# A change to a kernel

A Trainium2 kernel in raw Bass. Each change is traced through the code before it is run; then its result is given, and at the end why.

## The inputs

From the reference program:

~~~python
D_MODEL = 2048
BATCH = 1
SEQ = 256
DEPTH = 2
CHUNK = 64
EPS = 1e-6
NEG = -1e30
CONV_K = 4
HD_A = 128
W_A = D_MODEL // 2
H_A = W_A // HD_A
LOOKBACK = 8
BAND = (LOOKBACK + 1) * CHUNK
REL_MAX = 256
H_B = 4
W_B = D_MODEL // 2
HD_B = W_B // H_B
FORGET_BIAS = 3.0
W_C = D_MODEL // 2
N_BLK_C = 8
BLK_C = W_C // N_BLK_C
C_RG = 8.0
HD_D = 128
W_D = D_MODEL // 2
H_D = W_D // HD_D
EV_SIZES = (W_A, W_A, W_A, W_A, W_B, W_B, W_B, W_B, W_B, 2 * H_B)
OD_SIZES = (W_C, W_C, W_D, W_D, W_D, W_D, H_D, H_D)
EV_IN = sum(EV_SIZES)
OD_IN = sum(OD_SIZES)
W_EV = W_A + W_B
W_OD = W_C + W_D
N_EVEN = (DEPTH + 1) // 2
N_ODD = DEPTH // 2
HEAD_DIM = 128
ROPE_THETA = 10000.0
NORM_EPS = 1e-6
A_HEADS = 8
A_WIDTH = A_HEADS * HEAD_DIM
DIL_CONFIGS = ((128, 1), (512, 4), (2048, 16))
B_HEADS = 4
B_VDIM = 2 * HEAD_DIM
B_WIDTH = B_HEADS * B_VDIM
Q_BLOCK = 128
C_HEADS = D_MODEL // HEAD_DIM
C_WIDTH = C_HEADS * HEAD_DIM
MOBA_BLOCK = 256
MOBA_TOPK = 3
MOBA_Q_CHUNK = 16
def setup_inputs(seed=0):
    out = dict(first_inputs(seed))
    for name, value in second_inputs(seed + 1).items():
        if name != "x":
            out[name + "_2"] = value
    return out
def setup_inputs(seed=0):
    import zlib
    import numpy as np
    out = dict(_drawn_inputs(seed))
    spreads = {}
    factors = {'ev_qn_gain': 8.0,
     'ev_kn_gain': 8.0,
     'ev_rel_bias': 4.407,
     'od_conv_c_b': 3.769,
     'od_gate_b': 5.857,
     'od_onorm': 3.052,
     'norm_ab_2': 5.453,
     'subln_ab_2': 8.0,
     'norm_c_2': 8.0,
     'final_norm_2': 2.839}
    for name, (base, spread) in spreads.items():
        noise = np.random.default_rng([zlib.crc32(name.encode()), seed]).standard_normal(out[name].shape)
        drawn = base * np.exp(spread * noise) if base else spread * noise
        out[name] = jnp.asarray(drawn.astype(out[name].dtype))
    for name, factor in factors.items():
        out[name] = (out[name] * factor).astype(out[name].dtype)
    return out
~~~

## The kernel

This version passes the check below. Parts that the changes do not touch are left out, as marked.

~~~python
from contextlib import ExitStack
import concourse.bass as bass
from concourse import mybir
import numpy as np
from collections import namedtuple
from itertools import accumulate, cycle
F32 = mybir.dt.float32
F32R = mybir.dt.float32r
ALU = mybir.AluOpType
ACT = mybir.ActivationFunctionType
AX = mybir.AxisListType.X
D = 2048
# ... lines 13 to 15 left out
NRAW = 8
NHL = 6
LOOK = 5
TAIL = 4
WARM = 3
EARLY = 3
CONST = ["ident", "ones", "triu", "masku", "causal", "cos", "sin", "dilated"]
CWIDTH = {"ident": 128, "ones": 128, "triu": 128, "masku": 128, "causal": 384, "dilated": 384,
# ... lines 24 to 30 stand in the diff
    for name, w in parts:
        out[name] = (at, w)
        at += w
    return out, at
COFF, CW = offsets([(n, CWIDTH[n]) for n in CONST])
VOFF, VW = offsets(VEC)
ROFF, RW = offsets(ROW)
def constants():
# ... lines 39 to 45 left out
    def packed(m):
        return np.concatenate([m[:128, :128], m[128:, :]], axis=1).astype(np.float32)
    c["causal"] = packed(np.where(k <= q, 0.0, NEG))
    n = np.zeros((256, 256))
    for window, dil in ((128, 1), (512, 4), (2048, 16)):
        n += (k <= q) & ((q - k) % dil == 0) & (q - k <= window)
    c["dilated"] = packed(np.where(n > 0, np.log(np.maximum(n, 1)), NEG))
    inv = (np.float32(1.0) / np.power(np.float32(10000.0), np.arange(0, 128, 2, dtype=np.float32) / np.float32(128)))
    ang = (np.arange(256, dtype=np.float32)[:, None] * inv.astype(np.float32)[None, :]).astype(np.float32)
    c["cos"] = np.concatenate([np.cos(ang), np.cos(ang)], axis=1).T
# ... lines 56 to 61 stand in the diff
SUMMED = (("qd", 0), ("kd", 0), ("xc", 0), ("xc", 1))
def job_list():
    jobs = []
    def both(layer, name, w, c0, mode, kind):
        for b in range(2):
            jobs.append(Job(layer, name, b, w, c0 + 512 * b, 512, mode, kind, (0, 1, 2, 3)))
    def wide(layer, name, w, c0, kind, part=(0, 1, 2, 3)):
        for i in part:
            jobs.append(Job(layer, name, i, w, c0 + 256 * i, 256, "wide", kind, (0, 1, 2, 3)))
    def out(layer, w, order):
        for b in range(4):
            jobs.append(Job(layer, "out", b, w, 512 * b, 512, "tok", "add", order))
    w = "ev_w_in"
# ... lines 75 to 82 stand in the diff
    both(0, "ob", w, 7168, "tok", "gate")
    both(0, "zb", w, 8192, "tok", "gate")
    out(0, "ev_w_out", (2, 3, 0, 1))
    w = "od_w_in"
    for b in range(2):
        for name, c0 in (("qd", 2048), ("kd", 3072), ("vd", 4096)):
            if (name, b) in SUMMED:
                wide(1, name + "s", w, c0, "sum", (2 * b, 2 * b + 1))
# ... lines 91 to 98 left out
    for layer, w, wo, at in ((2, "w_in_ab_2", "w_out_ab_2", ((3072, 4096, 5120, 7168), (0, 1024, 2048, 6144))),
                             (3, "w_in_c_2", "w_out_c_2", ((1024, 3072, 5120, 7168), (0, 2048, 4096, 6144)))):
# ... lines 101 to 111 left out
def piece_list(jobs):
    pieces = []
    for j, J in enumerate(jobs):
# ... lines 115 to 123 left out
        if J.name == "out" and J.b == 1:
            b0, b1 = pieces[-16:-8], pieces[-8:]
            pieces[-16:] = [p for i in range(0, 8, 2) for p in b0[i:i + 2] + b1[i:i + 2]]
    return pieces
def program(nc, I, out):
    ctx = ExitStack()
    with ctx:
        def sb(name, cols, dt=F32, where=ctx):
            return where.enter_context(nc.sbuf_tensor(name, [128, cols], dt))
        def sem(name):
            return ctx.enter_context(nc.semaphore(name))
# ... lines 135 to 141 stand in the diff
        with ExitStack() as first:
            RAW = [sb(f"RAW{i}", 1024, F32, first) for i in range(NRAW)]
        WL = [sb(f"WL{i}", 1024, F32R) for i in range(NRAW)]
        WH = [sb(f"WH{i}", 1024, F32R) for i in range(NHL)]
        SC = sb("SC", 4096)
        C = sb("C", CW)
        ZC = sb("ZC", 1024)
        S5 = sb("S5", 2048)
        S6 = sb("S6", 2048)
# ... lines 151 to 154 left out
        S = [S0, S1, S2, S3, S4, S5, S6]
        ACC = [ctx.enter_context(nc.psum_tensor(f"ACC{i}", [128, 1024], F32)) for i in range(2)]
        PM = [ctx.enter_context(nc.psum_tensor(f"PM{i}", [128, 512], F32)) for i in range(4)]
# ... lines 158 to 160 left out
        def vec(name, a=0, b=None):
            o, w = VOFF[name]
            return VC[:, o + a:o + (w if b is None else b)]
        def row(name):
            o, w = ROFF[name]
            return RB[:, o:o + w]
        def two(x):
            return x.rearrange("p (t c) -> p t c", t=2)
        def tok(i):
            return two(S[i][:, :])
# ... lines 171 to 189 left out
        ssq, tot, rstd, unused = small(8), small(2), small(2), small(1)
        base = small_at[0]
        g8, nF, lf, av, tmp8 = two(small(16)), two(small(8)), two(small(8)), two(small(8)), two(small(8))
# ... lines 193 to 219 left out
        QD, KD, VD, XC, AA, ZD = 0, 1, 2, 3, 4, 6
# ... lines 221 to 241 left out
        def conv_parts(c, i):
            name, b = CONV[c]
            slot, first = {"qd": (QD, 0), "kd": (KD, 8), "vd": (VD, 16), "xc": (XC, 0)}[name]
# ... lines 245 to 251 left out
        jobs = job_list()
        pieces = piece_list(jobs)
        NP = len(pieces)
        J_OF = {(J.layer, J.name, J.b): j for j, J in enumerate(jobs)}
        FIRST, LAST = {}, {}
        for p, (j, k0, nk) in enumerate(pieces):
# ... lines 258 to 263 left out
        FEW = [j for j, J in enumerate(jobs) if J.kind == "few"]
# ... lines 265 to 268 left out
        def at_D(*key):
            return D_AT[J_OF[key]]
        def F(*key):
            return FIRST[J_OF[key]]
        def L(*key):
            return LAST[J_OF[key]]
# ... lines 275 to 279 left out
            return is_diff(a) and a % 2 == 0
        HO = list(accumulate(0 if first_of_pair(a) else 2 for a in range(40)))
        RC = list(accumulate(0 if is_diff(a) else 1 for a in range(40)))
        TURN = list(accumulate(0 if g >= 4 and first_of_pair(g - 4) else 1 for g in range(44)))
# ... lines 284 to 289 stand in the diff
        X_PARTS = ((0, 1), (1, 1), (2, 2), (4, 2), (6, 2), (8, 4), (12, 4))
        def part_of_x(i):
            return slice(256 * X_PARTS[i][0], 256 * sum(X_PARTS[i]))
        def begin_plan():
            put(-1, "warm")
# ... lines 295 to 320 left out
        def turn_gated_plan(layer, name):
            for q in range(4, 8):
                put(L(layer, name, (q - 4) // 2) + 3, "ty", (layer, q), 1)
        def out_plan(layer):
            put(F(layer, "out", 3) - 0.5, "root")
            if layer < 3:
                for q in range(8):
                    put(L(layer, "out", q // 2) + (1 if layer == 0 else 2), "xt", 8 * (layer + 1) + q, 1)
# ... lines 329 to 338 stand in the diff
            put(L(0, "ka", 1) + 2, "norm_qk")
            for i in range(2):
                put(L(0, "ka", 1) + 3 + 3 * i, "scale_k", i)
            at = L(0, "ka", 1) + 9
# ... lines 343 to 402 left out
        def plan2(layer):
# ... lines 404 to 407 left out
            first = 8 + 16 * (layer - 2)
# ... lines 409 to 450 left out
        s_hi, s_lo, s_mm, s_evA, s_evD = (sem(n) for n in ("s_hi", "s_lo", "s_mm", "s_evA", "s_evD"))
        s_xt, s_xh, s_xl, s_sq, s_tot, s_root, s_rstd, s_diag, s_bc, s_row = (
            sem(n) for n in ("s_xt", "s_xh", "s_xl", "s_sq", "s_tot", "s_root", "s_rstd", "s_diag", "s_bc", "s_row"))
        s_yt, s_yh, s_yl, s_finD, s_finG, s_gm = (sem(n) for n in ("s_yt", "s_yh", "s_yl", "s_finD", "s_finG", "s_gm"))
        s_qsq, s_bm, s_nq, s_nqr, s_nqG, s_nqD = (sem(n) for n in ("s_qsq", "s_bm", "s_nq", "s_nqr", "s_nqG", "s_nqD"))
        s_gt, s_gd, s_ga, s_mdg, s_mbc, s_msc, s_md, s_ms, s_mo, s_ma = (
            sem(n) for n in ("s_gt", "s_gd", "s_ga", "s_mdg", "s_mbc", "s_msc", "s_md", "s_ms", "s_mo", "s_ma"))
# ... lines 458 to 480 left out
        def split_parts(p):
            j, k0, nk = pieces[p]
            w = jobs[j].n
            src, hi, lo = (x[:, 0:nk * w] for x in (RAW[p % NRAW], WH[p % NHL], WL[p % NRAW]))
            if w < 128:
                both = WH[p % NHL][:, 0:2 * nk * w].rearrange("p (k h c) -> p k h c", k=nk, h=2)
# ... lines 487 to 495 left out
        x_rows = I["x"].rearrange("(t p) c -> p t c", p=128)
# ... lines 497 to 499 left out
        @block.sync
        def sync(e):
            def load_x(q):
                e.dma_start(X3[:, :, 512 * q:512 * q + 512], x_rows[:, :, 512 * q:512 * q + 512]).then_inc(s_x[q], 16)
# ... lines 504 to 510 stand in the diff
                        load_xT(1)
                    dst, src = dst[:, 512:1024], src[:, 512:1024]
                if p >= NRAW:
                    e.wait_ge(s_mm, p - NRAW + 1)
                e.dma_start(dst, src).then_inc(s_raw[p % NRAW], 16)
            def load_xT(i):
                e.dma_start(Y[:, part_of_x(i)], I["xT"][:, part_of_x(i)]).then_inc(s_xT[i], 16)
# ... lines 518 to 527 left out
            e.dma_start(VC[:, 16:VW], I["vec"][:, 16:VW]).then_inc(s_vec, 16)
# ... lines 529 to 533 left out
            for p in range(NRAW, NP):
                if p == again:
                    e.wait_ge(s_evD, at_D(2, "k1", 3))
                    e.dma_start(C[:, n_cos:n_dil], I["const"][:, n_cos:n_dil]).then_inc(s_tab, 16)
# ... lines 538 to 540 left out
                if p == 16:
                    e.dma_start(C[:, 0:n_dil], I["const"][:, 0:n_dil]).then_inc(s_con, 16)
                if p == 18:
                    e.dma_start(RB[:, :], I["row"].partition_broadcast(128)).then_inc(s_con, 16)
# ... lines 545 to 549 left out
        def tensor(e):
            read_out = {}
            def bank(b):
                if b in read_out:
                    e.wait_ge(*read_out[b])
                return PM[b][:, :]
            def products(p):
                j, k0, nk = pieces[p]
                J = jobs[j]
                w, acc = J.n, acc_of(j)
# ... lines 560 to 564 left out
                if p == FIRST[j] and j > 1:
                    if EVAC[jobs[j - 2].kind][0]:
                        e.wait_ge(s_evA, A_AT[j - 2])
                    if EVAC[jobs[j - 2].kind][1]:
                        e.wait_ge(s_evD, D_AT[j - 2])
                for kk in range(nk):
# ... lines 571 to 583 left out
                    if w < 128:
                        o, both = acc[0][0:2 * w, 0:256], WH[p % NHL][:, 2 * w * kk:2 * w * kk + 2 * w]
# ... lines 586 to 615 left out
            def last_products():
                assert all(step not in steps for p in range(NP - TAIL, NP) for x in around(p) for step, _, _ in x)
                for t in range(2):
                    for p in range(NP - TAIL, NP):
                        j, k0, nk = pieces[p]
# ... lines 621 to 634 left out
            def warm(_, b):
# ... lines 636 to 638 left out
            def xt(i, b):
                layer, q = divmod(i, 8)
                e.wait_ge(s_evD, at_D(layer - 1, "out", q // 2))
# ... lines 642 to 647 left out
                read_out[b] = (s_xl, 16 * layer + 2 * q + 2)
            def rms_b(layer, b):
                e.wait_ge(s_diag, layer + 1)
                e.matmul(bank(b)[:, 0:256], ones, row_at(layer), start=True, stop=True).then_inc(s_bc)
                read_out[b] = (s_row, layer + 1)
            def turn_rows(o, at, w, fold):
# ... lines 654 to 663 stand in the diff
                e.matmul(o[:, 0:4], con("triu"), lf[:, 0, :], start=True, stop=True)
                e.matmul(o[:, 4:8], con("triu"), lf[:, 1, :], start=True, stop=False)
                e.matmul(o[:, 4:8], ones, lf[:, 0, :], start=False, stop=True).then_inc(s_gt)
                read_out[b] = (s_gd, 7)
            def decay(h, b):
                e.wait_ge(s_mdg, h + 1)
                e.matmul(bank(b)[:, 0:256], ones, qk_slot(h)[:, 0:256], start=True, stop=True).then_inc(s_mbc)
                read_out[b] = (s_md, 6 * h + 2)
            def mscores(h, b):
                if h == 0:
                    e.wait_ge(s_evD, at_D(0, "kb", 3))
# ... lines 675 to 681 left out
            def qkT(a, b):
# ... lines 683 to 703 left out
            def pT(g, b):
                if g < 4:
                    e.wait_ge(s_ms, 5 * g + 2)
                    src = qk_slot(g)
                else:
# ... lines 709 to 712 left out
                    src = sc_slot(g)
                o = bank(b)
                for c, _, _ in BLK:
                    m = e.transpose(o[:, c:c + 128], src[:, c:c + 128], ident)
                m.then_inc(s_pt)
# ... lines 718 to 724 stand in the diff
                    return [tok(2)[:, t, c] for t in range(2)], 256, (2, "v0", h // 4)
                c = slice(128 * h, 128 * h + 128)
                return [tok(3 * n + 2 if layer else 5)[:, t, c] for t in range(2)], 128, (layer, f"v{n}" if layer else "va", h // 4)
            def pv(g, b):
                v, dv, job = values_of(g)
                e.wait_ge(s_pts, TURN[g])
                e.wait_ge(s_evA, at_A(*job))
                e.wait_ge(s_evD, at_D(*job))
# ... lines 733 to 753 left out
            def decays1(_, b):
                e.wait_ge(s_evD, at_D(1, "ab", 0))
                turn_rows(bank(b), S[XC][0:32, 0:256], 16, vec("eye16")[0:32, :]).then_inc(s_dt)
# ... lines 757 to 783 left out
            def delta_a(h, b):
                e.wait_ge(s_dg, h // 2 + 1)
                j = h % 4
                e.matmul(bank(b)[:, 0:256], ones, TT[:, 256 * j:256 * j + 256], start=True, stop=True).then_inc(s_pa)
# ... lines 788 to 839 left out
            def solve2(h, b):
                j = h % 4
                e.wait_ge(s_sd, 20 * (h // 4) + j + 1)
                e.matmul(bank(b)[:, 0:128], OFF[:, j, :], S[QD][:, 256 * h:256 * h + 128], start=True, stop=True).then_inc(s_so)
# ... lines 844 to 850 left out
            def solve4(h, b):
# ... lines 852 to 857 left out
                read_out[b] = (s_sd, 20 * (h // 4) + 12 + 2 * j + 2)
            def gate_lru(n, b):
                if n == 0:
                    e.wait_ge(s_gw, 16)
                o, GW, x = bank(b), feat(AA), feat(XC)[:, n, :]
# ... lines 863 to 869 stand in the diff
                     "gate_lru": gate_lru}
            def go(todo):
                for step, item, b in todo:
                    if step in steps:
                        steps[step](item, b)
            go(plan[-1])
            for p in range(NP - TAIL):
# ... lines 877 to 882 left out
        def scalar(e):
            e.dma_start(VC[:, 0:16], I["vec"][:, 0:16]).then_inc(s_vec0, 16)
            def split(p):
                src, hi, lo = split_parts(p)
                if p < EARLY:
# ... lines 888 to 891 left out
                    e.activation(hi[:, c], src[:, c], ACT.Copy).then_inc(s_hi0)
                    if p == 0:
                        x0(1)
                    c = slice(512, 1024)
                    src, hi = src[:, c], hi[:, c]
                e.wait_ge(*landed(p))
                if p >= NHL:
                    e.wait_ge(s_mm, p - NHL + 1)
                e.activation(hi, src, ACT.Copy).then_inc(s_hi)
            def evacuate(j, p):
# ... lines 902 to 911 stand in the diff
                        e.wait_ge(s_evD, D_AT[j] - 1 + t)
                        for h in range(4):
                            n = 8 * (2 * (s - 3) + J.b) + 4 * t + h
                            x = tok(s)[:, t, 512 * J.b + 128 * h:512 * J.b + 128 * h + 128]
                            if n:
                                e.wait_ge(s_qsq, n)
                            e.activation(S6[:, 1792:1920], x, ACT.Square,
                                         accum_out=sums[:, t, 4 * J.b + h:4 * J.b + h + 1]).then_inc(s_qsq)
                elif J.kind == "silu":
# ... lines 921 to 925 left out
                    for t in range(2):
                        e.activation(tok(0)[:, t, c], acc[t], ACT.Silu, scale=rstd[:, t:t + 1]).then_inc(s_evA)
                elif J.kind == "gate":
# ... lines 929 to 932 left out
                    for t in range(2):
                        if i:
                            e.wait_ge(s_gm, 2 * (i - 1) + t + 1)
                        e.activation(gate_ring(J.layer, t), acc[t], ACT.Sigmoid if J.name == "ob" else ACT.Silu,
                                     scale=rstd[:, t:t + 1]).then_inc(s_evA)
                elif J.kind == "conv":
# ... lines 939 to 942 left out
                    for i in range(2):
                        e.activation(conv_ring(k, i), acc[i], ACT.Copy).then_inc(s_evA)
                elif J.kind == "zd":
# ... lines 946 to 948 left out
                    for t in range(2):
                        e.activation(tok(ZD)[:, t, c], acc[t], ACT.Silu, scale=rstd[:, t:t + 1]).then_inc(s_evA)
                elif J.kind == "add":
                    for t in range(2):
                        e.wait_ge(s_evD, D_AT[j] - 1 + t)
# ... lines 954 to 957 left out
            def warm(_, b):
                e.wait_ge(s_warm, 1)
                e.activation(unused, S5[:, 1024:1025], ACT.Copy)
            def x0(n):
# ... lines 962 to 966 left out
                e.activation(XH3[:, n, :], Y[:, 256 * n:256 * n + 256], ACT.Copy, scale=gains[0][:, n:n + 1]).then_inc(s_xh)
            def xt(i, b):
                layer, q = divmod(i, 8)
                e.wait_ge(s_xt, i - 7)
                for kk in range(2):
                    n = 2 * q + kk
                    e.activation(XH3[:, n, :], PM[b][:, 256 * kk:256 * kk + 256], ACT.Copy, scale=gains[layer][:, n:n + 1]).then_inc(s_xh)
# ... lines 974 to 982 left out
            def rms_a(layer, _):
                e.wait_ge(s_tot, layer + 1)
                e.activation(rstd, tot, ACT.Sqrt, bias=vec("eps"), scale=1.0 / D).then_inc(s_root)
            def gates1(_, b):
                e.wait_ge(s_gd, 4)
                e.activation(tmp8, tmp8, ACT.Exp, scale=-1.0).then_inc(s_ga)
                e.wait_ge(s_ga, 1)
                e.activation(tmp8, tmp8, ACT.Ln, bias=1.0).then_inc(s_ga)
            def decay(h, _):
# ... lines 992 to 997 left out
            def pT(g, b):
                e.wait_ge(s_pt, TURN[g])
                e.activation(pt_slot(g), PM[b][:, 0:384], ACT.Copy).then_inc(s_pts)
            def norm_qk(_, b):
                for j in range(2):
                    e.wait_ge(s_qsq, 16 * j + 16)
                    e.activation(ssA[j], ssA[j], ACT.Sqrt, bias=vec("eps"), scale=1.0 / 128).then_inc(s_nq)
            def qkT(a, b):
# ... lines 1006 to 1008 left out
                e.activation(qk[:, 0:256], PM[b][:, 0:256], ACT.Copy, scale=qks).then_inc(s_qk)
                e.activation(qk[:, 256:512], PM[b][:, 256:512], ACT.Copy).then_inc(s_qk)
# ... lines 1011 to 1096 left out
            def turn_v(h, b):
                e.wait_ge(s_vt, h + 1)
                e.wait_ge(s_na, 4 * (h // 4) + 4)
                for t in range(2):
                    e.activation(feat(VD)[:, h, 128 * t:128 * t + 128], PM[b][:, 128 * t:128 * t + 128], ACT.Copy,
                                 scale=kn[:, t, h:h + 1]).then_inc(s_vc)
# ... lines 1103 to 1139 left out
            def onorm(half, _):
                hs = slice(4 * half, 4 * half + 4)
                e.wait_ge(s_sa, 8 * half + 8)
                e.activation(oss[:, :, hs], oss[:, :, hs], ACT.Sqrt, bias=vec("eps"), scale=1.0 / 128).then_inc(s_or)
            def gate_lru(n, b):
                e.wait_ge(s_lg, n + 1)
                e.activation(yc(n), PM[b][:, 0:256], ACT.Sigmoid, bias=vec("gb", n, n + 1)).then_inc(s_li)
                e.activation(feat(AA)[:, n, :], PM[b][:, 256:512], ACT.Sigmoid, bias=vec("gb", 8 + n, 9 + n)).then_inc(s_li)
            def decay_lru(n, _):
# ... lines 1149 to 1151 left out
                e.activation(feat(AA)[:, n, :], yc(n), ACT.Exp, scale=nsp8[:, n:n + 1]).then_inc(s_le)
                e.wait_ge(s_le, 2 * n + 1)
                e.activation(yc(n), yc(n), ACT.Tanh, scale=sp4[:, n:n + 1]).then_inc(s_le)
# ... lines 1155 to 1157 left out
            def gate_c(item, _):
                b, i = item
                z = ZC[:, 512 * i:512 * i + 512]
                e.wait_ge(s_evD, at_D(1, "zc", b) - 1 + i)
                e.activation(z, z, ACT.Silu).then_inc(s_zs)
            def split_c(item, _):
# ... lines 1164 to 1166 left out
                e.activation(YHA[:, 256 * n:256 * n + 512], Y3[:, b, 512 * i:512 * i + 512], ACT.Copy).then_inc(s_zh)
# ... lines 1168 to 1170 left out
            def subln(part, _):
                if part == 0:
                    e.wait_ge(s_dsq, 8)
                    e.activation(ss, ss, ACT.Sqrt, bias=vec("eps"), scale=1.0 / 256).then_inc(s_sln)
            steps = {"warm": warm, "xt": xt, "squares": squares, "root": root, "rms_a": rms_a, "gates1": gates1, "decay": decay, "pT": pT,
# ... lines 1176 to 1195 left out
            for t in range(2):
                c = slice(1536, 2048)
                e.wait_ge(s_evD, D_AT[-1] - 1 + t)
# ... lines 1199 to 1202 left out
                e.activation(rstd[:, t:t + 1], tot[:, t:t + 1], ACT.Sqrt, bias=vec("eps"), scale=1.0 / D).then_inc(s_root)
                e.wait_ge(s_rstd, 5 + t)
                for q in range(2):
                    c = slice(512 * q, 512 * q + 512)
                    e.wait_ge(s_gn, 2 * q + t + 1)
                    e.activation(Y3[:, t, c], Y3[:, t, c], ACT.Copy, scale=rstd[:, t:t + 1]).then_inc(s_endA)
# ... lines 1209 to 1211 left out
        def vector(e):
            def split(p):
                src, hi, lo = split_parts(p)
                if p < EARLY:
# ... lines 1216 to 1219 left out
                    e.tensor_tensor(lo[:, c], src[:, c], hi[:, c].bitcast(F32), ALU.subtract).then_inc(s_lo0)
# ... lines 1221 to 1223 left out
                    src, hi, lo = src[:, c], hi[:, c], lo[:, c]
                e.wait_ge(s_hi, p + 1)
                e.tensor_tensor(lo, src, hi.bitcast(F32), ALU.subtract).then_inc(s_lo)
            def evacuate(j, p):
                J, acc = jobs[j], acc_of(j)
                c = slice(512 * J.b, 512 * J.b + 512)
                if J.kind == "feat":
                    f = two(S[0 if J.name == "qb" else 1][:, 512 * J.b:512 * J.b + 512])
                    e.wait_ge(s_mm, p + 1)
                    e.tensor_reduce(f, halves_of(j), AX, ALU.add).then_inc(s_evD)
                    e.wait_ge(s_row, 1)
                    e.wait_ge(s_evD, D_AT[j] - 1)
# ... lines 1236 to 1247 stand in the diff
                    for t in range(2):
                        e.tensor_scalar(dst[:, t, c], acc[t], rstd[:, t:t + 1], None, ALU.mult).then_inc(s_evD)
                elif J.kind == "sum":
                    c, i = CONV.index((J.name[:2], J.b // 2)), J.b % 2
                    e.wait_ge(s_mm, p + 1)
                    if c > 1:
                        e.wait_ge(s_tap, 12 * c + 6 * i - 18)
                    e.tensor_reduce(two(conv_ring(c, i)), halves_of(j), AX, ALU.add).then_inc(s_evD)
                elif J.kind == "zc":
# ... lines 1257 to 1259 left out
                    for i in range(2):
                        e.tensor_tensor(two(ZC[:, 512 * i:512 * i + 512]), two(acc[i]), row2, ALU.mult).then_inc(s_evD)
                elif J.kind == "add":
                    e.wait_ge(s_mm, p + 1)
                    for t in range(2):
                        e.tensor_tensor(X3[:, t, c], acc[t], X3[:, t, c], ALU.add).then_inc(s_evD)
                elif J.kind == "rope":
# ... lines 1267 to 1270 left out
                    dst, t2 = feat(s)[:, 2 * J.b:2 * J.b + 2, :], two(S6[:, 512 * (r % 2):512 * (r % 2) + 512])
                    e.wait_ge(s_mm, p + 1)
                    e.tensor_reduce(dst, halves_of(j), AX, ALU.add).then_inc(s_evD)
# ... lines 1274 to 1276 left out
                    e.wait_ge(s_evD, D_AT[j] - 3)
                    for x, y in ((lo, hi), (hi, lo)):
                        e.tensor_tensor(t2[x], dst[y], sin[y], ALU.mult).then_inc(s_evD)
                    e.wait_ge(s_evD, D_AT[j] - 1)
                    e.tensor_tensor(dst, dst, cos, ALU.mult).then_inc(s_evD)
            def warm(_, b):
# ... lines 1283 to 1287 left out
            def xt(i, b):
# ... lines 1289 to 1294 left out
            def rms_a(layer, _):
                e.wait_ge(s_sq, 8 * layer + 8)
                e.tensor_reduce(tot, ssq.rearrange("p (t q) -> p t q", t=2), AX, ALU.add).then_inc(s_tot)
                e.wait_ge(s_root, layer + 1)
                e.reciprocal(rstd, rstd).then_inc(s_rstd)
                if layer == 0:
                    e.wait_ge(s_con, 32)
                if layer < 4:
# ... lines 1303 to 1305 left out
                    e.tensor_scalar(at[:, 128:256], ident, rstd[:, 1:2], None, ALU.mult).then_inc(s_diag)
            def rms_b(layer, b):
# ... lines 1308 to 1310 left out
                else:
                    if layer == 3:
                        e.wait_ge(s_tab, 16)
                    e.tensor_tensor(con("cos"), con("cos"), PM[b][:, 0:256], ALU.mult)
# ... lines 1315 to 1324 stand in the diff
                e.tensor_tensor(tmp8, tmp8, x, ALU.max).then_inc(s_gd)
                e.tensor_scalar(lf, x, 0.0, None, ALU.min).then_inc(s_gd)
                e.wait_ge(s_ga, 2)
# ... lines 1328 to 1334 stand in the diff
            def decay_row(h, _):
                dg = qk_slot(h)
                if h == 0:
                    e.wait_ge(s_gd, 8)
# ... lines 1339 to 1342 left out
            def decay(h, b):
# ... lines 1344 to 1346 left out
                e.tensor_tensor(sc[:, 0:128], PM[b][:, 0:128], cm[:, 0:128], ALU.add).then_inc(s_md)
                e.tensor_tensor(sc[:, 128:384], PM[b][:, 0:256], cm[:, 128:384], ALU.add).then_inc(s_md)
# ... lines 1349 to 1355 left out
                e.tensor_tensor(mt, nM, nF[:, :, h], ALU.add).then_inc(s_md)
            def mscores(h, b):
# ... lines 1358 to 1373 left out
            def norm_qk(_, b):
                e.scalar_tensor_tensor(qks, vec("qg"), 128.0 ** -0.5, vec("kg"), ALU.mult, ALU.mult).then_inc(s_nqr)
# ... lines 1376 to 1383 left out
            def scores(a, b):
# ... lines 1385 to 1387 left out
                if a < 8:
                    bias = bias_ring(a)
                    e.wait_ge(s_bm, a + 1)
                    e.scalar_tensor_tensor(sc[:, 0:128], PM[b][:, 0:128], ssA[0][:, 0, a:a + 1], bias[:, 128:256],
                                           ALU.mult, ALU.add).then_inc(s_msk)
                    e.scalar_tensor_tensor(sc[:, 128:384], PM[b][:, 128:384], ssA[0][:, 1, a:a + 1], bias,
                                           ALU.mult, ALU.add).then_inc(s_msk)
                else:
                    e.scalar_tensor_tensor(sc, PM[b][:, 0:384], 128.0 ** -0.5, con("dilated" if layer == 2 and n else "causal"),
                                           ALU.mult, ALU.add).then_inc(s_msk)
# ... lines 1398 to 1410 left out
            def mix2(i, _):
                p1, p2, r2 = sc_slot(12 + 2 * i), sc_slot(13 + 2 * i), cols(13 + 2 * i)[:, 2:4]
                e.wait_ge(s_mix, 5 * i + 3)
                for t, c in enumerate((slice(0, 128), slice(128, 384))):
                    e.wait_ge(s_mixA, 2 * i + 1 + t)
                    e.scalar_tensor_tensor(p2[:, c], p2[:, c], r2[:, t:t + 1], p1[:, c], ALU.mult, ALU.add).then_inc(s_mix)
# ... lines 1417 to 1429 left out
            def finish(item, _):
# ... lines 1431 to 1434 left out
                e.wait_ge(s_evA, at_A(layer, "za" if layer == 0 else "zs", pair // 2))
                e.tensor_tensor(Y3[:, 0, c], Y3[:, 0, c], tok(0)[:, 0, c], ALU.mult).then_inc(s_finD)
# ... lines 1437 to 1544 left out
                    e.tensor_tensor(A32, A32, vec("low16").unsqueeze(1).broadcast_to([128, 8, 32]), ALU.mult).then_inc(s_tri)
                    e.wait_ge(s_tri, base + 2)
                    e.tensor_tensor(A16, A32[:, :, 0:16], A32[:, :, 16:32], ALU.add).then_inc(s_tri)
                    e.tensor_copy(R16, vec("eye16").unsqueeze(1).broadcast_to([128, 8, 16])).then_inc(s_tri)
# ... lines 1549 to 1583 left out
            def solve2(h, b):
                j, v1 = h % 4, S[VD][:, 256 * h + 128:256 * h + 256]
# ... lines 1586 to 1647 left out
            steps = {"warm": warm, "xt": xt, "rms_a": rms_a, "rms_b": rms_b, "gates1": gates1, "gates2": gates2, "decay_row": decay_row,
# ... lines 1649 to 1688 left out
        def gpsimd(e):
            def evacuate(j, p):
# ... lines 1691 to 1705 left out
                elif J.kind == "sum":
                    x = two(conv_ring(CONV.index((J.name[:2], J.b // 2)), J.b % 2))
                    e.wait_ge(s_row, 2)
                    e.wait_ge(s_evD, D_AT[j])
                    e.tensor_tensor(x, x, row2, ALU.mult).then_inc(s_cx)
                elif J.kind == "conv":
                    k = CONV.index((J.name, J.b))
                    e.wait_ge(s_row, 2)
                    for i in range(2):
                        x = two(conv_ring(k, i))
                        e.wait_ge(s_evA, A_AT[j] - 1 + i)
                        e.tensor_tensor(x, x, row2, ALU.mult).then_inc(s_cx)
                elif J.kind == "rope":
                    s, r = int(J.name[1]) * 3 + (J.name[0] == "k"), ROPE.index(j)
                    dst = feat(s)[:, 2 * J.b:2 * J.b + 2, :]
                    e.wait_ge(s_evD, D_AT[j])
                    e.tensor_tensor(dst, dst, two(S6[:, 512 * (r % 2):512 * (r % 2) + 512]), ALU.add).then_inc(s_rot)
            def load_bias(h):
                b = bias_ring(h)
                e.dma_start(b, I["bias"][h]).then_inc(s_bias[h % 2], 16)
# ... lines 1726 to 1740 left out
            def finish(item, _):
# ... lines 1742 to 1745 left out
                e.wait_ge(s_evA, at_A(layer, "za" if layer == 0 else "zs", pair // 2))
                e.tensor_tensor(Y3[:, 1, c], Y3[:, 1, c], tok(0)[:, 1, c], ALU.mult).then_inc(s_finG)
# ... lines 1748 to 1764 left out
            def gate_w(_, b):
                e.wait_ge(s_tap, 96)
                e.dma_start(feat(AA), I["od_gate_w"].rearrange("n p c -> p n c")).then_inc(s_gw, 16)
# ... lines 1768 to 1777 left out
            def load_mask(_, b):
                e.wait_ge(s_mm, F(2, "v0", 0) + 1)
                e.dma_start(con("dilated"), I["const"][:, n_dil:n_dil + 384]).then_inc(s_mask, 16)
                e.dma_start(S5[:, 0:512], I["lam_ab_2"].partition_broadcast(128)).then_inc(s_lam, 16)
            def load_gain(_, b):
                e.wait_ge(s_yt, Y_AT[3, 3])
                e.dma_start(S0[:, :], I["final_norm_2"].partition_broadcast(128)).then_inc(s_fin, 16)
            def gained(b, _):
# ... lines 1786 to 1788 left out
                for t in range(2):
                    e.wait_ge(s_evD, at_D(3, "out", b) - 1 + t)
                    e.tensor_tensor(Y3[:, t, c], X3[:, t, c], S0[:, c], ALU.mult).then_inc(s_gn)
            steps = {"norm_qk": norm_qk, "scale_k": scale_k, "scores": scores, "finish": finish, "diag": diag, "tri": tri, "gate_w": gate_w,
                     "gate_lru": gate_lru, "gate_c": gate_c, "load_mask": load_mask, "load_gain": load_gain, "gained": gained}
            def go(todo):
                for step, item, b in todo:
                    if step in steps:
                        steps[step](item, b)
            for p in range(NP):
                before, after = around(p)
                go(before)
                for j in ENDS.get(p, ()):
                    evacuate(j, LAST[j])
                go(after)
def arrange(a):
# ... lines 1805 to 1821 stand in the diff
    own = t % 32 // 16 == c // 16
    parts = {
        "n0": col(a["ev_norm"][0]), "n1": col(a["od_norm"][0]), "n2": col(a["norm_ab_2"][0]), "n3": col(a["norm_c_2"][0]),
        "qg": col(a["ev_qn_gain"][0]), "kg": col(a["ev_kn_gain"][0]),
        "cw": a["od_conv_c_w"][0].reshape(4, 8, 128).transpose(2, 1, 0).reshape(128, 32),
        "cb": col(a["od_conv_c_b"][0]),
        "dw": a["od_conv_d_w"][0].reshape(4, 24, 128).transpose(2, 1, 0).reshape(128, 96),
        "gb": col(a["od_gate_b"][0]), "lam": col(a["od_lambda"][0]),
# ... lines 1830 to 1836 stand in the diff
            "subln": a["subln_ab_2"][0]}
    m["row"] = _np.ascontiguousarray(_np.concatenate([rows[n] for n, _ in ROW]))
    m["bias"] = _np.ascontiguousarray(a["ev_rel_bias"][0][:, 384 + t - _np.arange(256)[None, :]])
    m["od_gate_w"] = _np.ascontiguousarray(a["od_gate_w"][0])
    m["lam_ab_2"] = _np.ascontiguousarray(a["lam_ab_2"][0].reshape(512))
    m["final_norm_2"] = _np.ascontiguousarray(a["final_norm_2"])
# ... lines 1843 to 1859 left out
~~~

## The check

Each version is built for the chip and then run in the instruction-level simulator with its race detector on. The run must end, and the outputs must be finite and agree with the reference within bounds. A version can fail by a data race, a semaphore race, a deadlock, NaN or inf, wrong values, a read of memory that it has not written, or a refusal by the build. The simulator fills memory that was never written with NaN and refuses most reads of bytes that still belong to an earlier tile.

## Change 1, to the kernel above

~~~diff
--- before.py
+++ after.py
@@ -24,7 +24,7 @@
           "cos": 256, "sin": 256}
 VEC = [("n0", 16), ("n1", 16), ("n2", 16), ("n3", 16), ("qg", 1), ("kg", 1), ("cw", 32), ("cb", 8),
        ("dw", 96), ("gb", 16), ("lam", 8), ("eps", 1), ("og", 1),
-       ("low16", 32), ("own16", 32), ("eye16", 16), ("eye8", 8)]
+       ("low16", 32), ("own16", 32), ("eye16", 16)]
 ROW = [("ifb", 8), ("alog", 8), ("dtb", 8), ("subln", 256)]
 def offsets(parts):
     at, out = 0, {}
@@ -56,6 +56,7 @@
     c["sin"] = np.concatenate([np.sin(ang), -np.sin(ang)], axis=1).T
     return np.ascontiguousarray(np.concatenate([c[n].astype(np.float32) for n in CONST], axis=1))
 Job = namedtuple("Job", "layer name b w c0 n mode kind order")
+GW, VW3 = 8, 344
 EVAC = {"feat": (0, 2), "few": (0, 1), "copy": (1, 1), "qk": (0, 2), "silu": (2, 0), "gate": (2, 0), "zd": (2, 0),
         "conv": (2, 0), "sum": (0, 1), "zc": (0, 2), "add": (0, 2), "rope": (0, 4)}
 BLK = ((0, 0, 0), (128, 1, 0), (256, 1, 1))
@@ -75,8 +76,8 @@
     both(0, "va", w, 2048, "tok", "copy")
     wide(0, "qb", w, 4096, "feat")
     wide(0, "kb", w, 5120, "feat")
-    jobs.append(Job(0, "gif", 0, w, 9216, 8, "tok", "few", ()))
-    both(0, "vb", w, 6144, "tok", "copy")
+    for b in range(3):
+        jobs.append(Job(0, "vb", b, w, None, VW3, "tok", "copy", (0, 1, 2, 3)))
     both(0, "qa", w, 0, "tok", "qk")
     both(0, "ka", w, 1024, "tok", "qk")
     both(0, "za", w, 3072, "tok", "silu")
@@ -135,7 +136,7 @@
         VC = sb("VC", VW)
         RB = sb("RB", RW)
         SM = sb("SM", 224)
-        PAD = sb("PAD", 40)
+        PAD = sb("PAD", 48)
         X = sb("X", 2 * D)
         Y = sb("Y", 2 * D)
         XHL = sb("XHL", KT * 512, F32R)
@@ -284,6 +285,9 @@
         def masked(a):
             return 2 * a + 2 if a < 8 else a + 9
         plan = {}
+        def values_b(b):
+            first = GW if b == 0 else 0
+            return slice(VW3 * b + first - GW, VW3 * b + VW3 - GW), slice(first, VW3)
         def put(slot, step, item=0, wants=0):
             plan.setdefault(slot, []).append((step, item, wants))
         banks = cycle((0, 1, 2, 3))
@@ -329,10 +333,10 @@
                 put(L(layer, "out", 3) + 3, "rms_a", layer + 1)
                 put(L(layer, "out", 3) + 5, "rms_b", layer + 1, 1)
         def plan0():
-            at = L(0, "gif", 0)
-            put(at + 1, "gates1", 0, 1)
+            at = L(0, "vb", 0)
+            put(at + 1, "gates1")
             put(at + 3, "gates2", 0, 1)
-            at = L(0, "vb", 1) + 1
+            at = L(0, "vb", 2) + 1
             for h in range(4):
                 put(at + 5 * h - 3, "decay_row", h)
             rounds(("decay", "mscores", "pT", "pv"), range(4), at, 5)
@@ -504,7 +508,12 @@
             def load(p):
                 j, k0, nk = pieces[p]
                 dst = RAW[p % NRAW][:, 0:nk * jobs[j].n]
-                src = I[f"few{jobs[j].layer}"] if nk == 16 else I["w"][p - sum(FIRST[f] < p for f in FEW)]
+                if nk == 16:
+                    src = I["few1"]
+                elif jobs[j].n == VW3:
+                    src = I["wv"][p - F(0, "vb", 0)]
+                else:
+                    src = I["w"][p - sum(q < p and (pieces[q][2] == 16 or jobs[pieces[q][0]].n == VW3) for q in range(NP))]
                 if p < EARLY:
                     e.dma_start(dst[:, 0:512], src[:, 0:512]).then_inc(s_raw0[p], 16)
                     if p == 0:
@@ -654,10 +663,6 @@
                 for t in range(2):
                     m = e.matmul(o[:, w * t:w * t + w], at[:, 128 * t:128 * t + 128], fold, start=True, stop=True)
                 return m
-            def gates1(_, b):
-                e.wait_ge(s_evD, at_D(0, "gif", 0))
-                turn_rows(bank(b), S6[0:16, 512:768], 8, vec("eye8")[0:16, :]).then_inc(s_gt)
-                read_out[b] = (s_gd, 2)
             def gates2(_, b):
                 e.wait_ge(s_gd, 6)
                 o = bank(b)
@@ -718,7 +723,7 @@
                 read_out[b] = (s_pts, TURN[g])
             def values_of(g):
                 if g < 4:
-                    return [tok(2)[:, t, 256 * g:256 * g + 256] for t in range(2)], 256, (0, "vb", g // 2)
+                    return [tok(2)[:, t, 256 * g:256 * g + 256] for t in range(2)], 256, (0, "vb", (0, 1, 2, 2)[g])
                 layer, n, h = head_of(g - 4)
                 if is_diff(g - 4):
                     c = slice(256 * (h // 2), 256 * (h // 2) + 256)
@@ -863,7 +868,7 @@
                 e.matmul(o[:, 0:256], GW[:, n, 0:128], x, start=True, stop=True)
                 e.matmul(o[:, 256:512], GW[:, n, 128:256], x, start=True, stop=True).then_inc(s_lg)
                 read_out[b] = (s_li, 2 * n + 2)
-            steps = {"warm": warm, "xt": xt, "rms_b": rms_b, "gates1": gates1, "gates2": gates2, "decay": decay, "mscores": mscores, "qkT": qkT,
+            steps = {"warm": warm, "xt": xt, "rms_b": rms_b, "gates2": gates2, "decay": decay, "mscores": mscores, "qkT": qkT,
                      "scores": scores, "pT": pT, "pv": pv, "ty": ty, "decays1": decays1, "decays3": decays3, "norm_sum": norm_sum,
                      "turn_v": turn_v, "delta_a": delta_a, "delta_k": delta_k, "delta_q": delta_q,
                      "level_x": level_x, "level_y": level_y, "solve1": solve1, "solve2": solve2, "solve3": solve3, "solve4": solve4,
@@ -902,10 +907,11 @@
                 J, acc = jobs[j], acc_of(j)
                 c = slice(512 * J.b, 512 * J.b + 512)
                 if J.kind == "copy":
-                    dst = tok({"vb": 2, "va": 5, "v0": 2, "v1": 5}[J.name])[:, 0, c]
+                    o, c = values_b(J.b) if J.name == "vb" else (c, slice(0, 512))
+                    dst = tok({"vb": 2, "va": 5, "v0": 2, "v1": 5}[J.name])[:, 0, o]
                     e.wait_ge(s_mm, p + 1)
                     e.wait_ge(s_rstd, J.layer + 1)
-                    e.activation(dst, acc[0], ACT.Copy, scale=rstd[:, 0:1]).then_inc(s_evA)
+                    e.activation(dst, acc[0][:, c], ACT.Copy, scale=rstd[:, 0:1]).then_inc(s_evA)
                 elif J.kind == "qk":
                     s, sums = (3, ssA[0]) if J.name == "qa" else (4, ssA[1])
                     for t in range(2):
@@ -1236,12 +1242,16 @@
                     e.tensor_tensor(f, f, row2, ALU.mult).then_inc(s_evD)
                 elif J.kind == "few":
                     e.wait_ge(s_mm, p + 1)
-                    few = S6[0:16, 512:768] if J.name == "gif" else S[XC][0:32, 0:256]
-                    e.tensor_copy(few, acc[0][0:2 * J.n, 0:256]).then_inc(s_evD)
+                    e.tensor_copy(S[XC][0:32, 0:256], acc[0][0:2 * J.n, 0:256]).then_inc(s_evD)
                 elif J.kind == "copy":
-                    dst = tok({"vb": 2, "va": 5, "v0": 2, "v1": 5}[J.name])[:, 1, c]
+                    o, c = values_b(J.b) if J.name == "vb" else (c, slice(0, 512))
+                    dst = tok({"vb": 2, "va": 5, "v0": 2, "v1": 5}[J.name])[:, 1, o]
                     e.wait_ge(s_mm, p + 1)
-                    e.tensor_scalar(dst, acc[1], rstd[:, 1:2], None, ALU.mult).then_inc(s_evD)
+                    if J.name == "vb" and J.b == 0:
+                        for t in range(2):
+                            e.scalar_tensor_tensor(g8[:, t, :], acc[t][:, 0:GW], rstd[:, t:t + 1], row("ifb"),
+                                                   ALU.mult, ALU.add).then_inc(s_gd)
+                    e.tensor_scalar(dst, acc[1][:, c], rstd[:, 1:2], None, ALU.mult).then_inc(s_evD)
                 elif J.kind == "qk":
                     dst = tok(3 if J.name == "qa" else 4)
                     e.wait_ge(s_mm, p + 1)
@@ -1315,10 +1325,6 @@
                     e.tensor_tensor(con("sin"), con("sin"), PM[b][:, 0:256], ALU.mult).then_inc(s_row)
             def gates1(_, b):
                 x = g8[:, :, 4:8]
-                e.wait_ge(s_gt, 1)
-                for t in range(2):
-                    e.scalar_tensor_tensor(g8[:, t, :], PM[b][:, 8 * t:8 * t + 8], rstd[:, t:t + 1], row("ifb"),
-                                           ALU.mult, ALU.add).then_inc(s_gd)
                 e.wait_ge(s_gd, 2)
                 e.tensor_scalar(tmp8, x, -1.0, None, ALU.mult).then_inc(s_gd)
                 e.wait_ge(s_gd, 3)
@@ -1328,7 +1334,7 @@
                 e.wait_ge(s_gd, 5)
                 e.tensor_tensor(lf, lf, tmp8, ALU.subtract).then_inc(s_gd)
             def gates2(_, b):
-                e.wait_ge(s_gt, 2)
+                e.wait_ge(s_gt, 1)
                 e.tensor_scalar(nF, two(PM[b][:, 0:8]), -1.0, None, ALU.mult).then_inc(s_gd)
                 e.wait_ge(s_gd, 7)
                 e.tensor_tensor(av, g8[:, :, 0:4], nF, ALU.add).then_inc(s_gd)
@@ -1805,17 +1811,22 @@
     import numpy as _np
     def col(v):
         return v.reshape(-1, 128).T
-    m, packed = {}, []
+    m, packed, values = {}, [], []
     jobs = job_list()
     for j, k0, nk in piece_list(jobs):
         J = jobs[j]
-        x = a[J.w][0][128 * k0:128 * (k0 + nk), J.c0:J.c0 + J.n]
+        w = a[J.w][0][128 * k0:128 * (k0 + nk)]
+        if J.n == VW3:
+            w = _np.concatenate([w[:, 9216:9216 + GW], w[:, 6144:7168]], axis=1)
+            x = w[:, VW3 * J.b:VW3 * J.b + VW3]
+        else:
+            x = w[:, J.c0:J.c0 + J.n]
         x = _np.ascontiguousarray(x.reshape(nk, 128, J.n).transpose(1, 0, 2).reshape(128, nk * J.n))
         if nk == 16:
-            m[f"few{J.layer}"] = x
+            m["few1"] = x
         else:
-            packed.append(x)
-    m["w"] = _np.stack(packed)
+            (values if J.n == VW3 else packed).append(x)
+    m["w"], m["wv"] = _np.stack(packed), _np.stack(values)
     m["x"] = _np.ascontiguousarray(a["x"][0])
     m["xT"] = _np.ascontiguousarray(a["x"][0].T.reshape(16, 128, 256).transpose(1, 0, 2).reshape(128, 4096))
     t, c = _np.arange(128)[:, None], _np.arange(32)[None, :]
@@ -1830,7 +1841,7 @@
         "og": col(a["od_onorm"][0]),
         "eps": _np.full((128, 1), EPS, _np.float32),
         "low16": (own & (c % 16 < t % 16)).astype(_np.float32), "own16": own.astype(_np.float32),
-        "eye16": (c[:, :16] == t % 16).astype(_np.float32), "eye8": (c[:, :8] == t % 8).astype(_np.float32),
+        "eye16": (c[:, :16] == t % 16).astype(_np.float32),
     }
     m["vec"] = _np.ascontiguousarray(_np.concatenate([parts[n] for n, _ in VEC], axis=1))
     rows = {"ifb": a["ev_if_bias"][0], "alog": a["od_a_log"][0], "dtb": a["od_dt_bias"][0],
~~~

### Trace

1. Hunks in order:
   - `VEC` drops `eye8`, 8 columns.
   - `GW, VW3 = 8, 344` is added at module level.
   - `gif` and two 512-wide `vb` jobs become three 344-wide `vb` jobs.
   - `PAD` goes from 40 to 48.
   - `values_b` is new.
   - `plan0` drops the bank for `gates1` and keys on `vb` 0 and 2.
   - `load` takes its source from `few1`, `wv` or `w`.
   - TensorE loses `gates1`. `values_of` renames its job, and the step table follows.
   - ScalarE `copy` slices `acc[0]`.
   - VectorE `few` is simplified. `copy` adds two reads of `acc[t][:, 0:GW]` into `g8` with `s_gd`.
   - VectorE `gates1` loses its reads, and `gates2` waits `s_gt` 1.
   - `arrange` packs `wv` and drops `eye8`.

2. Space. `VC` shrinks by 8 columns and `PAD` grows by 8, and both lie before `X`. The addresses from `X` onward are therefore the same. The remaining use of `turn_rows` takes `eye16`, which stays.

3. Column arithmetic. 3 × 344 = 1032 = 8 + 1024.
   - `values_b(0)` gives output 0:336 and source 8:344, 336 columns each.
   - `values_b(1)` gives 336:680 from 0:344.
   - `values_b(2)` gives 680:1024 from 0:344.
   - The packing puts columns 9216:9224 first and then 6144:7168, so source column 8 of job 0 is value column 0. This matches.

4. Could the global `GW` be damaged by `o, GW, x = bank(b), feat(AA), ...` in TensorE's `gate_lru`? That assignment is local to that function, and VectorE's `evacuate` reads the module name. No clash.

5. Pieces. The lines that choose `nk` are left out. For width 344 two k-tiles fill 688 of 1024 columns, and three would not fit. With `nk` 2, each `vb` job has 8 pieces and the three have 24. `I["wv"][p - F(0, "vb", 0)]` runs 0 to 23 in list order, because the interleaving of `out` jobs does not touch the `vb` pieces. For a later ordinary piece, the sum counts every earlier `few` and `vb` piece, and `packed` omits exactly those. The indices agree. The first three pieces, which load in halves, come before `vb`, since `va` is listed earlier.

6. The matmul that writes width 344 into `acc[t]` is in left-out lines, so whether its output is cut to `w` cannot be read. In bytes, 344 × 4 = 1376, within one 2 KiB bank.

7. Semaphore `s_gd`. The evacuation of `vb` 0 makes 1 and 2. `gates1` waits 2 and makes 3, then 4 by the max and 5 by the min. ScalarE waits 4, makes `s_ga` 1 and 2, and VectorE's subtract makes 6. TensorE's `gates2` waits 6 and increments `s_gt` once, so VectorE's `wait_ge(s_gt, 1)` is right. `nF` makes 7, which is the bank's `read_out`, and `av` makes 8, which `decay_row` awaits. All increments are VectorE's and in order. No count is lost.

8. Slots. `gates1` is at L(vb,0)+2 or later, because `at` is L and the put is at+1; the evacuation is at L. `gates2` is at L+3. `decay_row` 0 is at L(vb,2)−2. With eight pieces per job these stay in order, and no engine waits for a later step of itself.

9. Correction to step 8: `at + 1` is L(vb,0)+1, not +2. It still follows the evacuation at L, so the order stands.

10. Inputs of the new instruction. `rstd` comes from VectorE's own reciprocal in `rms_a`, before `va` is evacuated. `row("ifb")` is in `RB`, loaded with `s_con`; VectorE's `rms_a` waits `s_con` 32 at layer 0, which needs both 16-steps. `g8` is small SBUF memory of 2 × 8, and the operand has one PSUM tensor, legal for VectorE.

11. Values. `values_of` gives jobs 0, 1, 2, 2 for heads 0 to 3. Head 0 needs 0:256, within job 0. Head 1 needs 256:512, ending in job 1. Head 2 needs 512:768, ending in job 2. Head 3 needs job 2. The thresholds are monotone, so the earlier jobs are covered.

12. Reuse of `ACC`. Job j+2 waits `s_evA` and `s_evD` of job j. VectorE's `tensor_scalar` with `s_evD` comes after the two small reads in its strict FIFO, so those reads precede the release.

13. Who else touches the banks during the evacuation? Before the change, ScalarE read `acc[0]` and VectorE read `acc[1]` for a `copy` job, one engine per half. Now ScalarE runs `e.activation(dst, acc[0][:, c], ...)` with columns 8:344, and VectorE runs `acc[t][:, 0:GW]` with t = 0, columns 0:8 of the same `acc[0]`. Is there a wait between them?

14. ScalarE waits `s_mm` p+1 and `s_rstd` 1, which is long met. VectorE waits `s_mm` p+1 and issues the t = 0 read at once. Both start from the same increment, and neither waits for the other: `s_evA` and `s_gd` do not enter. The columns are disjoint, but `acc[0]`, 512 fp32 wide, is one bank on all four quadrants. The Trainium skill, page "PSUM — Partial Sum Buffer", states that ScalarE-read against VectorE-read on one bank and quadrant collides even at disjoint columns, returning wrong data or an error. The ScalarE read streams 336 columns, so the short VectorE read lies inside it.

15. The t = 1 read and the following `tensor_scalar` both touch `acc[1]` from VectorE alone, so only `acc[0]` is shared. Jobs 1 and 2 skip the block.

16. Weighing. Indices, counts, slots and reads of written memory all close. One access does not: the read of `acc[0]` by two engines released by the same `s_mm` value, in job `vb` 0, on practically every schedule. A second, weaker doubt is the unseen matmul output width. If the detector counts two reads of one bank as a conflict, the forecast is a PSUM bank conflict there; if it counts only writes, the version should pass.

Verdict before the run: it fails with a data race (chance of passing: 45 in 100).

### Result

The version failed with a data race.

~~~text
PsumBankConflict: PSUM bank conflict (core 0): Activation READ(ACC0) and the earlier DVE READ(ACC0) both use PSUM bank 0, partitions 0-31, and nothing orders them: the earlier instruction is DVE instruction #105 and engine Activation is only synchronized with DVE instructions through #99.
Prior Instruction I-16253 : DVE TensorScalarPtr wait:S[s_mm]>=56 out=[dt.float32@SM_set+13:[[224, 128], [1, 8]]] in=[dt.float32@ACC0_set:[[1024, 128], [1, 8]], dt.float32@SM_set+10:[[224, 128], [1, 1]], dt.float32@RB_set:[[280, 128], [1, 8]]] op0=AluOpType.mult reverse0=False op1=AluOpType.add reverse1=False apply_transpose=False is_tensor_scalar_addr=False is_scalar_tensor_tensor=True is_tensor_tensor_scan=False negate_second_output=False  update:S[s_gd]++1
Current Instruction I-13002 : ACT Activation wait:S[s_rstd]>=1 out=[dt.float32@S2_set:[[2048, 128], [1, 336]]] in=[dt.float32@ACC0_set+8:[[1024, 128], [1, 336]], 0, dt.float32@SM_set+10:[[224, 128], [1, 1]], 0] func=ActivationFunctionType.Copy  update:S[s_evA]++1
~~~

## Trying a fix

Steps 13 and 14 found it: I-16253 (DVE, `ACC0`, 8 columns) and I-13002 (Activation, `ACC0_set+8`, 336 columns) share bank 0. ScalarE must wait for `s_gd` 1, which the t = 0 read increments; `acc[1]` has only VectorE readers.

~~~diff
--- before.py
+++ after.py
@@ -912,4 +912,6 @@
                     e.wait_ge(s_mm, p + 1)
                     e.wait_ge(s_rstd, J.layer + 1)
+                    if J.name == "vb" and J.b == 0:
+                        e.wait_ge(s_gd, 1)
                     e.activation(dst, acc[0][:, c], ACT.Copy, scale=rstd[:, 0:1]).then_inc(s_evA)
                 elif J.kind == "qk":
~~~

The wait orders ScalarE's read of `acc[0]` after VectorE's. All increments of `s_gd` come from VectorE in order, so those after the first are safe for this wait. The new risk is a cycle, but the `qk` evacuation already makes ScalarE wait for VectorE's work on the same job. No count or space changes. A later fault in left-out lines could still have been hidden. Chance of passing: 88 in 100.

The patched version passed the check.

The run confirms that one wait for `s_gd` 1 closes the fault and that no cycle arises in the simulator; the patched version was not run on a chip. The patch cures the fault and gives up the overlap of ScalarE's read with VectorE's t = 0 read.

## Why change 1 failed

The rule is on the page of step 14: two engines on one PSUM bank and quadrant collide, read against read and at disjoint columns included. Before the change, ScalarE read only `acc[0]` and VectorE only `acc[1]` in a `copy` job, which kept them apart without a wait. The page measured error status 1004 and wrong data for this pairing, so a chip is exposed too when the reads overlap.

The trace in hindsight. The forecast was right. Steps 13 and 14 decided it, and their finding of two unordered reads of one bank holds. That the short read lies inside the long one (step 14), on practically every schedule (step 16), is a guess about timing: the message shows only that nothing orders the two reads. The result settles the doubt in step 16 whether the detector counts two reads: it does. The patched version passed, so the unseen matmul width of step 6 caused no failure in the simulator.

Step 8 is false at "`gates1` is at L(vb,0)+2 or later"; it is L(vb,0)+1, as step 9 corrected. Steps 5 and 6 rested partly on left-out lines: the piece size (`nk` 2, eight pieces per job) and the matmul output. The message's `s_mm` 56 does not by itself prove the piece size.

To carry over. When an access to a PSUM accumulator is added on one engine, check whether another engine accesses the same bank and quadrant and whether a wait orders the two, even for disjoint columns and reads only.
